# A change to a kernel

A Trainium2 kernel in raw Bass. Each change is traced through the code before it is run; then its result is given, and at the end why.

## The inputs

From the reference program:

~~~python
D_MODEL = 1024
BATCH = 1
SEQ = 256
DEPTH = 2
HEAD_DIM = 64
N_HEADS_A = 8
N_HEADS_B = 8
D_A = N_HEADS_A * HEAD_DIM
D_B = N_HEADS_B * HEAD_DIM
D_MIX = D_A + D_B
D_IN = 4 * D_A + 4 * D_B
SPLIT_POINTS = (D_A, 2 * D_A, 3 * D_A, 4 * D_A,
                4 * D_A + D_B, 4 * D_A + 2 * D_B, 4 * D_A + 3 * D_B)
DILATED_PATTERNS = ((128, 1), (512, 4), (2048, 16))
MOBA_BLOCK = 256
MOBA_TOPK = 3
MOBA_QCHUNK = 128
ROPE_THETA = 500000.0
ROPE_DIM = HEAD_DIM // 4
RMS_EPS = 1e-6
NEG_INF = -1e30
GRID_W = 64
CTX_LEN = 256
N_SUB = 3
D_FF = 2816
NA_HEADS = 8
NA_HEAD_DIM = 64
NA_KH = 8
NA_KW = 16
ML_HEADS = 4
ML_HEAD_DIM = 128
ML_CHUNK = 128
ROPE_THETA_2 = 10000.0
SG_CHUNK = 128
SG_WIDTH = 2048
SG_GROUPS = 8
NA_WIDTH = NA_HEADS * NA_HEAD_DIM
ML_WIDTH = ML_HEADS * ML_HEAD_DIM
MIX_WIDTH = NA_WIDTH + ML_WIDTH
N_GATES = 4 * ML_HEADS
P_EVEN = 3 * NA_WIDTH + 4 * ML_WIDTH + N_GATES
N_EVEN = (DEPTH + 1) // 2
N_ODD = DEPTH // 2
EPS = 1e-6
def setup_inputs(seed=0):
    out = dict(first_inputs(seed))
    for name, value in second_inputs(seed + 1).items():
        if name != "x":
            out[name + "_2"] = value
    return out
def setup_inputs(seed=0):
    import zlib
    import numpy as np
    out = dict(_drawn_inputs(seed))
    spreads = {}
    factors = {'pre_norm_gain': 3.022,
     'post_norm_gain': 3.651,
     'b_ada': 2.821,
     'b_mod_2': 2.726,
     'norm_g_2': 2.909,
     'na_rpb_2': 25.931,
     'ml_head_g_2': 22.818,
     'sg_ln_g_2': 8.0,
     'sg_ln_b_2': 41.68,
     'sg_b_s_2': 3.138}
    for name, (base, spread) in spreads.items():
        noise = np.random.default_rng([zlib.crc32(name.encode()), seed]).standard_normal(out[name].shape)
        drawn = base * np.exp(spread * noise) if base else spread * noise
        out[name] = jnp.asarray(drawn.astype(out[name].dtype))
    for name, factor in factors.items():
        out[name] = (out[name] * factor).astype(out[name].dtype)
    return out
~~~

## The kernel

This version passes the check below. Parts that the changes do not touch are left out, as marked.

~~~python
import itertools
from contextlib import ExitStack
import numpy as np
import concourse.bass as bass
from concourse import mybir
F32 = mybir.dt.float32
F32R = mybir.dt.float32r
I32 = mybir.dt.int32
ALU = mybir.AluOpType
ACT = mybir.ActivationFunctionType
AXX = mybir.AxisListType.X
D = 1024
FF = 2816
NEG = -1.0e30
CONST_COLS = dict(ident=128, ones=1, half=2, invf=8, fsel=2, acos=128, asin=128, ncm=64)
BLK_COLS = 768
MLM_COLS = 1024
def _offsets(cols):
    out, at = {}, 0
    for k, n in cols.items():
        out[k] = (at, n)
        at += n
    return out, at
CO, NCONST = _offsets(CONST_COLS)
VEC_COLS = dict(c=24, pre=16, ng=48, bs=8, gb=2)
VO, NVEC = _offsets(VEC_COLS)
def shape_constants():
    c = np.zeros((128, NCONST), np.float32)
    def put(name, a):
        o, n = CO[name]
        c[:a.shape[0], o:o + n] = a.reshape(a.shape[0], n)
    put("ident", np.eye(128, dtype=np.float32))
    put("ones", np.ones((128, 1), np.float32))
    put("half", np.full((128, 2), -0.5, np.float32))
    invf = np.power(np.float32(500000.0), -np.arange(0, 16, 2, dtype=np.float32) / np.float32(16)).astype(np.float32)
# ... lines 36 to 49 left out
    put("ncm", np.tile(np.where(inw, 0.0, 8 * NEG).astype(np.float32), (2, 1)))
# ... lines 51 to 64 left out
HALVES = [(0, 6), (6, 11)]
WHOLE = [(0, 11)]
class Queue:
    def __init__(self, sem):
        self.sem, self.n, self.items = sem, 0, []
    def op(self, fn, *after, inc=True):
        self.items.append((list(_flat(after)), fn, inc))
        if inc:
            self.n += 1
            return (self.sem, self.n)
        return None
    @property
    def last(self):
        return (self.sem, self.n)
    def run(self, eng):
        seen = {}
        for after, fn, inc in self.items:
# ... lines 82 to 91 left out
SEMS = {}
def _flat(x):
    for a in x:
        if a is None:
            continue
        if isinstance(a, tuple) and a and isinstance(a[0], str):
            yield a
        else:
            yield from _flat(a)
class Buf:
    def __init__(self, ap):
        self.ap, self.rel, self.busy = ap, [], False
class Ring:
    def __init__(self, bufs):
        self.bufs, self.i = bufs, 0
    def take(self):
        for _ in self.bufs:
            b = self.bufs[self.i % len(self.bufs)]
            self.i += 1
            if not b.busy:
                break
        assert not b.busy, "still in use"
        b.busy = True
        return b
def free(b, *tokens):
    b.rel, b.busy = list(_flat(tokens)), False
def build(nc, I, out):
    ctx = ExitStack()
    with ctx:
        SB0, SB1 = 16512, 229312
        ctx.enter_context(nc.sbuf_tensor("sb_all", [128, (SB1 - SB0) // 4], F32))
        place = [SB0]
        def sb(name, shape, dt=F32, at=None):
            n = (4 * int(np.prod(shape[1:])) + 31) // 32 * 32
            if at is None:
                at = place[0]
                place[0] += n
            assert at + n <= SB1, (name, at + n - SB1)
            return nc.alloc_sbuf_tensor_at("sb_" + name, shape, dt, offset=at)
        def sem(name):
            SEMS[name] = ctx.enter_context(nc.semaphore(name))
            return name
        SEMS.clear()
        PE, DV, AC, PO = (Queue(sem(n)) for n in ("s_pe", "s_dve", "s_act", "s_pool"))
        SP, AQ = Queue(sem("s_sp")), AC
        bank = [Buf(ctx.enter_context(nc.psum_tensor(f"bank{i}", [128, 512], F32))) for i in range(8)]
        ALLB, BA, BB = Ring(bank), Ring(bank[:4]), Ring(bank[4:])
        NSLOT = 7
        slots = []
        for i in range(NSLOT):
            s = Buf(sb(f"w{i}", [128, 2, 512]))
            s.sem, s.n = sem(f"s_w{i}"), 0
            slots.append(s)
        WR = Ring(slots)
        X = sb("X", [128, 2, D])
        XC = sb("XC", [128, 2, D])
        XN = sb("XN", [128, 2, D])
        hTh, hTl = (sb(f"hT{i}", [128, 8, 512], F32R) for i in "hl")
        hT = (hTh, hTl)
        SPL = []
        for i in range(4):
            b = Buf(None)
            b.h, b.l = (sb(f"sp{i}{x}", [128, 2, 512], F32R) for x in "hl")
            SPL.append(b)
        SPR = Ring(SPL)
        cst = sb("cst", [128, NCONST])
        vec = sb("vec", [128, NVEC])
        G = [Buf(sb(f"G{i}", [128, D])) for i in range(3)]
        acc = Ring([Buf(sb(f"acc{i}", [128, 512])) for i in range(4)])
        ball = sb("ball", [128, 512])
        PG = sb("PG", [128, D])
        SG = Ring([Buf(sb(f"sg{i}", [128, 512])) for i in range(2)])
        TM = Ring([Buf(sb(f"tm{i}", [128, 512])) for i in range(2)])
        sil = sb("sil", [128, 24])
        gbt = sb("gbt", [8, 2])
        mods = sb("mods", [128, 10, 2, 8])
        small = sb("small", [128, 160])
        posi = sb("posi", [128, 2], I32)
        sb_ssq = sb("ssq", [128, 2, 2])
        junk = sb("junk", [128, 128])
        ang, kk, rcs = (sb(x, [128, 2, 2, 8]) for x in ("ang", "kk", "rcs"))
        stats = [sb(f"stat{l}", [128, 8, 4]) for l in range(2)]
        st_, hs, nst, hr = sb("mlst", [128, 4, 24]), sb("mlhs", [128, 16]), sb("nast", [128, 8, 8]), sb("mlhr", [128, 8])
        sums = sb("sgsum", [128, 2, 8])
        arena_at = place[0]
        AW = (SB1 - arena_at) // 4
        arena = sb("arena", [128, AW])
        def C(name):
            o, n = CO[name]
            return cst[:, o:o + n]
        def V(name, a=0, b=None):
            o, n = VO[name]
            return vec[:, o + a:o + (n if b is None else b)]
        ident = C("ident")
        ones = C("ones").to_broadcast([128, 128])
        def carve(at, *dims):
            n = int(np.prod(dims))
            assert at + n <= AW, (at, n)
            v = arena[:, at:at + n]
            if len(dims) == 1:
                return v
            names = "abc"[:len(dims)]
            return v.rearrange(f"p ({' '.join(names)}) -> p {' '.join(names)}",
                               **{names[i]: dims[i] for i in range(1, len(dims))})
        more = []
        for i in range(13):
            b = Buf(sb(f"wx{i}", [128, 2, 512], at=arena_at + i * 4096))
            b.sem, b.n = sem(f"s_wx{i}"), 0
            more.append(b)
        WR.bufs = slots + more
        def load_small(q, pairs, name, *after):
            s = sem(name)
            for n, (o, i) in enumerate(pairs):
                q.op(lambda e, o=o, i=i: e.dma_start(o, i).then_inc(SEMS[s], 16), *(after if n == 0 else ()), inc=False)
            return (s, 16 * len(pairs))
        def stream(parts):
            s = WR.take()
            first = True
            for view, src in parts:
                o = view(s.ap)
                SP.op(lambda e, o=o, src=src, s=s: e.dma_start(o, src).then_inc(SEMS[s.sem], 16),
                      *(s.rel if first else ()), inc=False)
                s.n += 16
                first = False
            return s, (s.sem, s.n)
        def stream_row(w, k0, n0):
            src = w[k0 * 128:(k0 + 1) * 128, n0:n0 + 1024].rearrange("p (h n) -> p h n", h=2)
            return stream([(lambda ap: ap[:, :, :], src)])
        def plan():
            def tile(key, w, kc0, kc1, n0):
                for k0 in range(kc0, kc1, 2):
                    yield key, [(lambda ap: ap[:, :, :], w[k0 * 128:(k0 + 2) * 128, n0:n0 + 512].rearrange("(k p) n -> p k n", p=128))]
            def ffn_plan(l, f, parts):
                wi, wo = I["ffn_w_in"][l, f], I["ffn_w_out"][l, f]
                for b0, b1 in parts:
                    for s11 in range(b0, b1):
                        for k0 in range(0, 8, 2):
                            yield ("up", l, f, s11), [
                                (lambda ap, h=h: ap[:, :, h * 256:(h + 1) * 256],
                                 wi[k0 * 128:(k0 + 2) * 128, h * FF + s11 * 256:h * FF + s11 * 256 + 256]
                                 .rearrange("(k p) n -> p k n", p=128)) for h in range(2)]
                    for nh in range(2):
                        yield from tile(("down", l, f, b0, nh), wo, b0 * 2, b1 * 2, nh * 512)
# ... lines 235 to 261 left out
        LOOK, RAW = [3], 2
        def load_more():
            while len(raw) < RAW:
                t = next(todo, None)
                if t is None:
                    return
                nth[0] = nth[0] + 1 if t[0] == nth[1] else 0
                nth[1] = t[0]
                raw.append((t[0], nth[0], *stream(t[1])))
        def prime():
            load_more()
            while len(ahead) < LOOK[0] and raw and any(not b.busy for b in SPL):
                key, i, s, ld = raw.pop(0)
                u = SPR.take()
                r = s.ap[:, :, :]
                th = act(u.h[:, :, :], r, ACT.Copy, ld, u.rel)
                q = PO if at_end[0] else lo_on[0][i % len(lo_on[0])]
                tl = tt(u.l[:, :, :], r, u.h[:, :, :].bitcast(F32), ALU.subtract, th, q=q)
                free(s, tl)
                ahead.append((key, u, th, tl))
                load_more()
        def next_w(key):
            prime()
            got = ahead.pop(0)
            assert got[0] == key, (got[0], key)
            return got[1:]
        def mm(out, a, b, start, stop, *after, inc=False):
            return PE.op(lambda e: e.matmul(out, a, b, start=start, stop=stop), *after, inc=inc)
        def tr(out, a, *after, inc=False):
            p = a.shape[0]
            return PE.op(lambda e: e.transpose(out, a, ident[0:p, 0:p]), *after, inc=inc)
        def act(out, a, f, *after, **kw):
            return AC.op(lambda e: e.activation(out, a, f, **kw), *after)
        def tt(out, a, b, op, *after, q=None):
            return (q or DV).op(lambda e: e.tensor_tensor(out, a, b, op), *after)
        def ts(out, a, s1, s2, op0, op1, *after, q=None, **kw):
            if op1 is None:
                return (q or DV).op(lambda e: e.tensor_scalar(out, a, s1, None, op0, **kw), *after)
            return (q or DV).op(lambda e: e.tensor_scalar(out, a, s1, s2, op0, op1, **kw), *after)
        def stt(out, a, s, b, op0, op1, *after):
            return DV.op(lambda e: e.scalar_tensor_tensor(out=out, in0=a, scalar=s, in1=b, op0=op0, op1=op1), *after)
        def ttr(out, a, b, scale, op0, op1, accum, init, *after):
            return DV.op(lambda e: e.tensor_tensor_reduce(out=out, in0=a, in1=b, scale=scale, scalar=init,
                                                          op0=op0, op1=op1, accum_out=accum), *after)
        def cp(out, a, *after, q=None):
            q = q or DV
            if q is AC:
                return act(out, a, ACT.Copy, *after)
            return q.op(lambda e: e.tensor_copy(out, a), *after)
        turn = [0]
        def cp2(out, a, *after):
            turn[0] += 1
            return cp(out, a, *after, q=AC if turn[0] % 2 else DV)
        sm_at = [0]
        def sm(n):
            a = sm_at[0]
            sm_at[0] += n
            assert sm_at[0] <= 160, "small"
            return small[:, a:a + n]
        def rstd_of(r, ss, n, w, eps, *after):
            h = C("half")[:, 0:1].to_broadcast([128, w])
            t = ts(ss, ss, 1.0 / n, eps, ALU.mult, ALU.add, *after, q=PO)
            return tt(r, ss, h, ALU.pow, t, q=PO)
        def rstd_of_parts(r, parts, *after):
            t = stt(r, parts[:, :, 0], 1e-6, parts[:, :, 1], ALU.add, ALU.add, *after)
            return tt(r, r, C("half"), ALU.pow, t, q=PO)
        t_mem = PO.op(lambda e: e.memset(ball[:, :], 0.0))
        t_cst = load_small(SP, [(vec[:, :], I["vecs"][:, :]), (cst[:, :], I["consts"][:, :])], "s_cst")
        t_sil = act(sil[:, :], V("c"), ACT.Silu, t_cst)
        t_ball = load_small(PO, [(ball[0:48, :], I["ball"][:, :])], "s_ball", t_mem)
        rcos, rsin = rcs[:, 0, :, :], rcs[:, 1, :, :]
        def rope_tables():
            posf = sm(2)
            t = cp(posf, posi[:, :], [t_x, t_cst])
            for i in range(2):
                t = tt(ang[:, i, :, :], posf.unsqueeze(2).to_broadcast([128, 2, 8]),
                       C("invf").unsqueeze(1).to_broadcast([128, 2, 8]), ALU.mult, t)
            MAGIC = 12582912.0
            i2p = float(np.float32(1 / (2 * np.pi)))
            for i in range(2):
                t = ts(kk[:, i, :, :], ang[:, i, :, :], i2p, 0.25 * (1 - i), ALU.mult, ALU.add, t)
            t = ts(kk[:, :, :, :], kk[:, :, :, :], MAGIC, -MAGIC, ALU.add, ALU.add, t)
            c1 = 6.28125
            c2 = float(np.float32(np.round((2 * np.pi - c1) * 2 ** 20) / 2 ** 20))
            c3 = float(np.float32(2 * np.pi - c1 - c2))
            fl = lambda a: a.rearrange("p a b c -> p (a b c)")
            for cc in (c1, c2, c3):
                t = stt(fl(ang[:, :, :, :]), fl(kk[:, :, :, :]), -cc, fl(ang[:, :, :, :]), ALU.mult, ALU.add, t)
            t = ts(ang[:, 0, :, :], ang[:, 0, :, :], float(np.float32(np.pi / 2)), None, ALU.add, None, t)
            pi = float(np.nextafter(np.float32(np.pi), np.float32(0)))
            t = ts(fl(ang[:, :, :, :]), fl(ang[:, :, :, :]), pi, -pi, ALU.min, ALU.max, t)
            return act(fl(rcs[:, :, :, :]), fl(ang[:, :, :, :]), ACT.Sin, t)
        M = {}
        owed = []
        def mod_reduce(accs, tks, nh, targets, ring):
            todo = []
            for x, (ci, name, kind, extra) in enumerate(targets):
                a, tk = accs[x], tks[x]
                p = ring.take()
                if kind == "gate":
                    te = mm(p.ap[:, :], ones, a.ap[:, :], True, True, tk, p.rel, inc=True)
                else:
                    for c4 in range(4):
                        te = tr(p.ap[:, c4 * 128:(c4 + 1) * 128], a.ap[:, c4 * 128:(c4 + 1) * 128], tk, p.rel, inc=c4 == 3)
                free(a, te)
                todo.append((p, te, name, kind, extra))
            def evacuate():
                for p, te, name, kind, extra in todo:
                    if kind == "gate":
                        g, dep, mul = extra
                        o = g.ap[:, nh * 512:(nh + 1) * 512]
                        if mul is None:
                            tv = act(o, p.ap[:, :], ACT.Copy, te, g.rel, scale=dep)
                        else:
                            tv = tt(o, p.ap[:, :], mul[:, nh * 512:(nh + 1) * 512], ALU.mult, te, g.rel, dep)
                        free(p, tv)
                    else:
                        idx, gain = extra
                        o = mods[:, idx, 0 if kind == "shift" else 1, nh * 4:nh * 4 + 4]
                        i = p.ap[:, :].rearrange("p (c q) -> p c q", c=4)
                        tv = DV.op(lambda e, o=o, i=i: e.reduce_sum(o, i, axis=AXX), te)
                        free(p, tv)
                        if kind == "scale":
                            tv = stt(o, o, 1.0, gain[:, nh * 4:nh * 4 + 4], ALU.add, ALU.mult, tv)
                    M.setdefault(name, []).append(tv)
            return evacuate
        def settle(n=100):
            while owed and n:
                mod_reduce(*owed.pop(0), BB if any(not b.busy for b in BB.bufs) else BA)()
                n -= 1
        def vectors():
            out_ = []
            for l in range(2):
                n = f"a{l}"
                for i, t in enumerate(((0, n + "sh", "shift", (l, None)),
                                       (0, n + "sc", "scale", (l, V("pre", l * 8, l * 8 + 8))),
                                       (0, n + "gt", "gate", (G[l], "post", PG)))):
                    out_.append((I["w_ada"][l], i * 1024, l * 6 + i * 2, [t]))
            gi = {(0, 0): 2, (0, 1): 1, (0, 2): 2, (1, 0): 0, (1, 1): 1, (1, 2): 2}
            for l in range(2):
                for j in range(3):
# ... lines 403 to 405 left out
                    tg = [[(1, n + "sh", "shift", (2 + l * 3 + j, None))], [(1, n + "sc", "scale", (2 + l * 3 + j, gain))],
                          [(1, n + "gt", "gate", (G[gi[l, j]], half, None))]]
                    if l == 0 and j < 2:
                        tg[0].append((2, n + "xsh", "shift", (8 + j, None)))
                        tg[1].append((2, n + "xsc", "scale", (8 + j, gain)))
                    if l == 0 and j == 0:
                        tg[2].append((2, n + "xgt", "gate", (G[0], half, None)))
                    for i in range(3):
                        out_.append((I["w_mod"][l], (3 * j + i) * 1024, 12 + l * 18 + (3 * j + i) * 2, tg[i]))
            return out_[:5] + out_[6:8] + out_[5:6] + out_[8:]
        VECTORS = vectors()
        loads = ((w, k0, n0) for w, n0, _, _ in VECTORS[2:] for k0 in range(8))
        loaded = []
        def load_ahead(depth):
            while len(loaded) < depth:
                t = next(loads, None)
                if t is None:
                    return
                loaded.append(stream_row(*t))
        def first_loads():
            for nh in range(2):
                for k0 in range(0, 8, 2):
                    for w, n0, _, _ in VECTORS[:2]:
                        src = w[k0 * 128:(k0 + 2) * 128, n0 + nh * 512:n0 + nh * 512 + 512]
                        yield stream([(lambda ap: ap[:, :, :], src.rearrange("(k p) n -> p k n", p=128))])
        first = first_loads()
        def first_half(nh, got):
            accs, tks = [acc.take() for _ in range(2)], []
            for v in range(2):
                row = VECTORS[v][2] + nh
                tks.append(ts(accs[v].ap[:, :], ball[:, :], ident[:, row:row + 1], None, ALU.mult, None, accs[v].rel, t_ball,
                              t_cst))
            for k0 in range(0, 8, 2):
                tiles = [got.pop(0) for _ in range(2)]
                for k in range(2):
                    for v in range(2):
                        s, ld = tiles[v]
                        sc = sil[:, k0 + k:k0 + k + 1]
                        o = accs[v].ap[:, :]
                        tks[v] = stt(o, s.ap[:, k, :], sc, o, ALU.mult, ALU.add, ld, t_sil, tks[v])
                        if k == 1:
                            free(s, tks[v])
                yield
            for v in range(2):
                owed.append(([accs[v]], [tks[v]], nh, VECTORS[v][3]))
        def mod_all():
            for w, n0, row, targets in VECTORS[2:]:
                while any(t[2] == "gate" and t[3][0].busy for t in targets):
                    yield "wait"
                for x, t in enumerate(targets):
                    if t[2] == "gate":
                        t[3][0].busy = True
                        if t[3][1] == "post":
                            l = row // 6
                            assert l == 0 or "a0gt" in M
                            tp = load_small(AQ, [(PG[:, :], I["post_norm_gain"][l:l + 1, :].partition_broadcast(128))],
                                            f"s_pg{l}", M.get("a0gt"))
                            targets[x] = (*t[:3], (t[3][0], tp, PG))
                while sum(not b.busy for b in acc.bufs) < 2 * len(targets):
                    settle(1)
                accs, tks = {}, {}
                for nh in range(2):
                    for x in range(len(targets)):
                        a = accs[nh, x] = acc.take()
                        tks[nh, x] = ts(a.ap[:, :], ball[:, :], ident[:, row + nh:row + nh + 1], None, ALU.mult, None,
                                        a.rel, t_ball, t_cst)
                for k in range(8):
                    load_ahead(3)
                    s, ld = loaded.pop(0)
                    for x, (ci, *_) in enumerate(targets):
                        for nh in range(2):
                            o = accs[nh, x].ap[:, :]
                            sc = sil[:, ci * 8 + k:ci * 8 + k + 1]
                            tks[nh, x] = stt(o, s.ap[:, nh, :], sc, o, ALU.mult, ALU.add, ld, t_sil, tks[nh, x])
                            if nh == 1 and x == len(targets) - 1:
                                free(s, list(tks.values()))
                            yield
                for nh in range(2):
                    owed.append(([accs[nh, x] for x in range(len(targets))], [tks[nh, x] for x in range(len(targets))],
                                 nh, targets))
                if len(targets) == 2:
                    for _ in range(4):
                        yield
            settle()
            yield
        filler = mod_all()
        rate, credit = [0.0], [0.0]
        def tick(n=1):
            credit[0] += rate[0] * n
            while credit[0] >= 1:
                credit[0] -= 1
                next(filler, None)
        def pump(n):
            for _ in range(n):
                next(filler, None)
        def need(name):
            while len(M.get(name, ())) < 2:
                if any(name == t[1] for o in owed for t in o[3]):
                    settle(1)
                else:
                    assert next(filler, None) != "wait"
            return M[name]
        R = {"hT": [], "XN": [], "arena": [], "ssq": []}
        ssq = sb_ssq
        def square(src, j, nh, dep, q):
            c = slice(nh * 512, (nh + 1) * 512)
            o, i, a = XN[:, j, c], src[:, j, c], ssq[:, j, nh:nh + 1]
            if q is AC:
                return act(o, i, ACT.Square, dep, R["XN"], R["ssq"], accum_out=a, scale=1 / 32)
            return ttr(o, i, i, 1 / 1024, ALU.mult, ALU.add, a, 0.0, dep, R["XN"], R["ssq"])
        def norm_hT(*a, **kw):
            return drive(norm_steps(*a, **kw))
        def norm_steps(src, dep, idx, names, col0, squares=None, res=None):
# ... lines 519 to 534 left out
            if col0 == 0 and groups_ == 1:
                at_end[0] = True
                prime()
                at_end[0] = False
# ... lines 539 to 544 left out
            for group in groups:
# ... lines 546 to 559 left out
                for c2, p, t_ in banks:
                    b = SG.take()
                    tv = []
                    for h in range(2):
# ... lines 564 to 568 left out
                        else:
                            tv.append(act(o, i, ACT.Identity, t_, tsh, tsc, b.rel, scale=sc, bias=sh))
                    free(p, tv)
                    if c2 == 0:
                        t12 = []
                        for h in range(2):
                            o = b.ap[:, h * 256:h * 256 + 256]
                            c = (slice(None), h, slice(col0, col0 + 256))
                            t1 = cp(hTh[c], o, tv[h], R["hT"])
                            t12.append([t1, tt(hTl[c], o, hTh[c].bitcast(F32), ALU.subtract, t1, R["hT"])])
                        free(b, t12)
                        res += t12
# ... lines 581 to 585 left out
                    t1 = cp(hTh[c], tb, tv, R["hT"], q=AC if c2 % 2 else DV)
                    t2 = tt(hTl[c], tb, hTh[c].bitcast(F32), ALU.subtract, t1, R["hT"], q=PO if c2 % 2 else DV)
                    free(b, t1, t2)
                    res += [[t1, t2]] * 2
# ... lines 590 to 592 left out
        def transpose_tok(dst, src, nch, dep, rel, ring):
            res = []
            for c2 in range(nch // 2):
                p = ring.take()
                for h in range(2):
                    for j in range(2):
                        t_ = tr(p.ap[:, h * 256 + j * 128:h * 256 + j * 128 + 128],
                                src[:, j, (c2 * 2 + h) * 128:(c2 * 2 + h + 1) * 128], dep, p.rel, inc=h == 1 and j == 1)
                tv = cp2(dst[:, c2 * 2:c2 * 2 + 2, 0:256], p.ap[:, :].rearrange("p (a b) -> p a b", a=2), t_, rel)
                free(p, tv)
                res.append(tv)
            return res, t_
        def transpose_parts(dst, src, nch, dep, rel, ring):
            res = []
            for c2 in range(nch // 2):
# ... lines 608 to 613 left out
                pb = p.ap[:, :].rearrange("p (a b) -> p a b", a=2)
                t1 = act(dst[0][c], pb, ACT.Copy, t_, rel)
                t2 = tt(dst[1][c], pb, dst[0][c].bitcast(F32), ALU.subtract, t1, rel)
                free(p, t2)
                res += [[t1, t2]] * 2
            return res, t_
        def tok_unit(key, parts, kc0, at, banks, cols, dep, first, last, toks):
            u = next_w(key)
            tok_pair(u, parts, at, banks, cols, range(len(cols)), dep, first, last, toks)
            free(u[0], toks)
        def tok_pair(u, parts, at, banks, cols, which, dep, first, last, toks):
            u, wh, wl = u
            ah, al = parts
            for x in which:
                for k in range(2):
                    kc, fi = at + k, first and k == 0
                    o, c = banks[x].ap[:, :], slice(cols[x], cols[x] + 128)
                    mm(o, ah[:, kc, c], u.h[:, k, :], fi, False, wh, dep[kc], banks[x].rel if fi else None)
                    mm(o, ah[:, kc, c], u.l[:, k, :], False, False, wl)
                    toks[x] = mm(o, al[:, kc, c], u.h[:, k, :], False, last and k == 1, inc=k == 1)
        deferred = []
        def flush():
            while deferred:
                deferred.pop(0)()
# ... lines 638 to 651 left out
        def gemm_out(name, halves, ring, half_done=None):
            banks = [[ring.take() for _ in range(2)] for _ in range(2)]
            toks = [[None, None], [None, None]]
            for i, (kc0, parts, dep) in enumerate(halves):
                for nh in range(2):
                    for k0 in (0, 2):
# ... lines 658 to 668 left out
        def drive(gen, others=()):
            others = list(others)
            while True:
                try:
                    next(gen)
                except StopIteration as e:
                    return e.value
                for o in others:
                    next(o, None)
        def rest(gen):
            for _ in gen:
                pass
        def pairs_of(gen):
            for _ in gen:
                next(gen, None)
                yield
        def rope_half(tq, dep):
            v = tq.rearrange("p j (h d) -> p j h d", d=64)
            t1, t2 = v[:, :, :, 0:8], v[:, :, :, 8:16]
            co = rcos.unsqueeze(2).to_broadcast([128, 2, 8, 8])
            si = rsin.unsqueeze(2).to_broadcast([128, 2, 8, 8])
            b = TM.take()
            w = [b.ap[:, i * 128:(i + 1) * 128].rearrange("p (j h d) -> p j h d", j=2, h=8) for i in range(4)]
# ... lines 692 to 694 left out
            td = tt(w[3], t1, si, ALU.mult, dep)
            te = tt(t1, w[0], w[1], ALU.subtract, ta, tb, td)
            tf = tt(t2, w[2], w[3], ALU.add, tc_, td)
            free(b, te, tf)
            return [te, tf]
        def block1(l, xdep, sq=None):
            n = f"a{l}"
            if l == 0:
                th = []
                steps = norm_steps(X, xdep, l, n, 0, sq, th)
                start(steps)
                assert not any(b.busy for b in more)
                R["arena"] = [b.rel for b in more]
            else:
                th = norm_hT(X, xdep, l, n, 0, sq)
            a0 = R["arena"]
            blk = carve(0, 2, 384)
            tq = [Buf(carve(768 + i * 1024, 2, 512)) for i in range(2)]
            for b in tq:
                b.rel = list(_flat([a0]))
            TQ = Ring(tq)
# ... lines 716 to 722 left out
            PB = Ring([Buf(carve(o + i * 384, 384)) for i in range(3)])
            PT = Ring([Buf(carve(o + 1152 + i * 384, 384)) for i in range(3)])
# ... lines 725 to 727 left out
            T = {}
            def project(kind, g, ring=BA):
                banks, toks = yield from gemm_tok(ring, ("b1", l, kind, g), hT, (0, 128), 8, th)
                R["hT"] = [toks[1]]
                if kind in "qk":
# ... lines 733 to 738 left out
                    def post():
                        res, tl = transpose_tok(qT[g] if kind == "q" else kT[g], b.ap, 4, [tr2, tc], a0, BB)
                        free(b, tl)
                        T[kind, g] = res
                    deferred.append(post)
                else:
                    dst = vv[g] if kind == "v" else sg[g]
                    T[kind, g] = [act(dst[:, j, :], banks[j].ap[:, :], ACT.Copy if kind == "v" else ACT.Silu, toks[j], a0)
                                  for j in range(2)]
                    for j in range(2):
                        free(banks[j], T[kind, g][j])
                yield
            def attention(g):
                st = {}
                for i in range(8 + 3):
                    if i < 8:
                        h, pr, po = i, i // 2, 64 * (i % 2)
                        S = BB.take()
                        q, k = qT[g], kT[g]
                        mm(S.ap[:, 0:128], q[po:po + 64, pr, 0:128], k[po:po + 64, pr, 0:128], True, True,
                           T["q", g], T["k", g], S.rel)
                        T["s", g] = t_ = mm(S.ap[:, 128:384], q[po:po + 64, pr, 128:256], k[po:po + 64, pr, :], True, True, inc=True)
                        b = PB.take()
                        m, r = stat[:, i, 0:2], stat[:, i, 2:4]
# ... lines 763 to 766 left out
                        free(S, ta, tb)
                        ta = act(b.ap[:, 0:128], b.ap[:, 0:128], ACT.Exp, ta, scale=-1.0, bias=m[:, 0:1],
                                 accum_out=r[:, 0:1])
                        tb = act(b.ap[:, 128:384], b.ap[:, 128:384], ACT.Exp, tb, scale=-1.0, bias=m[:, 1:2],
# ... lines 771 to 806 left out
            def gated(g):
                c = slice(g * 512, (g + 1) * 512)
                return [tt(y[:, j, c], y[:, j, c], sg[g][:, j, :], ALU.mult, T["y", g], T["g", g][j]) for j in range(2)]
            def finish(g, ty):
                tyT[g], tl = transpose_parts(yT[g], y[:, :, g * 512:(g + 1) * 512], 4, ty, T["s", g], BB)
                R["XN"] = [tl]
# ... lines 813 to 836 left out
            AB = itertools.chain(A, Bt)
# ... lines 838 to 849 left out
            def half_done(nh, banks, toks):
                for j in range(2):
                    b = (SG if nh else TM).take()
                    tb4.append(b)
                    tsq.append(act(b.ap[:, :], banks[j].ap[:, :], ACT.Square, toks[j], b.rel,
                                   accum_out=ss[:, j * 2 + nh:j * 2 + nh + 1], scale=1 / 32))
                    tg[j, nh] = tt(b.ap[:, :], banks[j].ap[:, :], G[l].ap[:, nh * 512:(nh + 1) * 512], ALU.mult, tsq[-1],
                                   gt, b.rel)
                    free(banks[j], tg[j, nh])
            O = gemm_out(("b1o", l), [(0, yT[0], lambda: tyT[0]), (4, yT[1], lambda: tyT[1])], BA, half_done)
# ... lines 860 to 885 left out
        def context_norm():
            T_ctx.append((yield from norm_steps(XC, [t_xc, t_xc], 8, "m00x", 256)))
        def residuals(dst, banks, toks, nh, g, gdep, xdep, res, squares=True):
            c = slice(nh * 512, (nh + 1) * 512)
            tm, ta, sq = [TM.take(), TM.take()], [], []
# ... lines 891 to 973 left out
                def add(x, nh, banks, toks):
                    dst, _, _, _, g = streams[x]
                    sq.extend(residuals(dst, banks[2 * x:2 * x + 2], toks[2 * x:2 * x + 2], nh, g, tgt[x], [res[x], th],
                                        res[x], x == 0 and b1 == 11))
# ... lines 978 to 991 left out
                    def context_tail():
                        for i, u in enumerate(kept):
                            tok_pair(u, (gTh, gTl), 2 + 2 * i, banks, cols, (2, 3), tg, False, 4 + 2 * i == nch, toks)
                            free(u[0], toks)
                            prime()
                        add(1, nh, banks, toks)
                        R["arena"] = [PE.last]
                        free(streams[1][4], res[1])
                        return res[1]
# ... lines 1001 to 1004 left out
        def mixer_small():
            return carve(12288, 8, 16), carve(12800, 512)
        def even_mixer(xdep, sq):
# ... lines 1008 to 1014 left out
            def context_norm():
                for a, b in zip(thx, (yield from norm_steps(XC, cdep, 9, "m01x", 256))):
                    th.append([a, b])
# ... lines 1018 to 1020 left out
            def area(*dims):
                v = carve(at[0], *dims)
                at[0] += int(np.prod(dims))
                return v
# ... lines 1025 to 1032 left out
            U = Ring(SG.bufs + [Buf(PG[:, i * 512:(i + 1) * 512]) for i in range(2)])
            PT = TM
# ... lines 1035 to 1038 left out
            TQ = Ring([Buf(xcf[:, 0:1024].rearrange("p (a b) -> p a b", a=2))])
            y = XN
            T = {}
# ... lines 1042 to 1091 left out
                        def post(jj=jj, bv=bv, tc=tc, b=b):
                            res, tl = transpose_tok(dst[:, :, jj * 128:jj * 128 + 256], bv, 4, tc, a0, BB)
                            free(b, tl)
                            T[kind] += res
# ... lines 1096 to 1123 left out
            def scan(o, init, lo, back, dep):
                sl = slice(lo, lo + 256)
                f = (lambda ap: ap[:, sl][:, ::-1]) if back else (lambda ap: ap[:, sl])
                return DV.op(lambda e: e.tensor_tensor_scan(f(o), f(r_a), f(r_f), init, ALU.mult, ALU.add), dep)
# ... lines 1128 to 1144 left out
            def mlstm(h):
                S = [BB.take() for _ in range(2)]
# ... lines 1147 to 1173 left out
                fc = fcol.rearrange("p (j r) -> p r j", j=2)[:, 2 * h:2 * h + 2, :]
                te = [act(us[c].ap[:, :], us[c].ap[:, :], ACT.Exp, tn, bias=nm[:, c:c + 1]) for c in range(4)]
                t_ = tt(fl_.rearrange("p (d j) -> p d j", d=2), nm.rearrange("p (d j) -> p d j", d=2), fc, ALU.subtract, tn,
                        T["F"])
                tfl = act(fl_, fl_, ACT.Exp, t_)
                yield
                tp = []
                for c in range(4):
                    tp.append(ttr(us[c].ap[:, :], us[c].ap[:, :], S[c % 2].ap[:, :], float(np.float32(128 ** -0.5)),
                                  ALU.mult, ALU.add, den[:, c:c + 1], 0.0, te[c], s_))
                for j in range(2):
                    free(S[j], tp[j], tp[2 + j])
# ... lines 1186 to 1190 left out
                for j in range(2):
                    ta = act(us[j].ap[:, :], us[j].ap[:, :], ACT.Copy, t_, scale=rn[:, j:j + 1])
                    ta = stt(us[j].ap[:, :], us[2 + j].ap[:, :], rn[:, 2 + j:3 + j], us[j].ap[:, :], ALU.mult, ALU.add, ta)
                    free(us[2 + j], ta)
# ... lines 1195 to 1207 left out
                pv = BB.take()
                for j, (pt, tb) in enumerate(pts):
                    for x in range(4):
                        tb = mm(pv.ap[:, j * 128:(j + 1) * 128], pt.ap[:, x * 128:(x + 1) * 128],
                                mv[:, x, h * 128:(h + 1) * 128], x == 0, x == 3, tb, T["mv"], pv.rel, inc=x == 3)
                    free(pt, tb)
                yc = 512 + h * 128
                tc = []
                for j in range(2):
                    tc.append(cp(y[:, j, yc:yc + 128], pv.ap[:, j * 128:(j + 1) * 128], tb, R["XN"]))
                    tq_ = act(junk[:, :], y[:, j, yc:yc + 128], ACT.Square, tc[-1], AC.last,
                              accum_out=hs[:, j * 4 + h:j * 4 + h + 1])
                    tc.append(tq_)
# ... lines 1221 to 1223 left out
            def nattn():
                st = {}
                NU = Ring([Buf(carve(11776, 512)), Buf(carve(12288, 512))])
                NP = Ring([Buf(xcf[:, i * 512:(i + 1) * 512]) for i in range(2)])
# ... lines 1228 to 1231 left out
                def bias_load(h):
                    return load_small(SP, [(nb[h % 2].ap[ph * 64:ph * 64 + 64, :],
                                            I["na_rpb"][:, h, (1 - ph) * 64:(7 - ph) * 64]) for ph in range(2)],
                                      f"s_nb{h}", nb[h % 2].rel, cdep)
                def bias_scaled(h, t_):
                    b = nb[h % 2].ap.rearrange("p (a c) -> p a c", a=6)
                    return stt(b, b, 8.0, C("ncm").unsqueeze(1).to_broadcast([128, 6, 64]), ALU.mult, ALU.add, t_)
                tnext = bias_load(0)
                for i in range(18):
                    if i < 16:
                        h, j = i // 2, i % 2
                        pr, po = h // 2, 64 * (h % 2)
                        S = BB.take()
                        T["s", 0] = t_ = mm(S.ap[:, :], nqT[po:po + 64, pr, j * 128:(j + 1) * 128], nkT[po:po + 64, pr, :], True, True,
                                T["nq"], T["nk"], S.rel, inc=True)
                        if j == 0:
                            tnb = bias_scaled(h, tnext)
# ... lines 1249 to 1259 left out
                        ta = tt(q[:, 2:3], q[:, 0:1], q[:, 1:2], ALU.min, ta, tb)
                        ta = act(u.ap[:, :], u.ap[:, :], ACT.Exp, ta, tb, scale=-1.0, bias=q[:, 2:3], accum_out=q[:, 3:4])
                        st[i] = (u, q, ta)
                    if 1 <= i <= 16:
# ... lines 1264 to 1273 left out
                    if i >= 2:
# ... lines 1275 to 1277 left out
                        for x in range(4):
                            t_ = mm(p.ap[:, 0:64], pt.ap[:, x * 128:(x + 1) * 128], nv[:, x, h * 64:h * 64 + 64], x == 0,
                                    x == 3, tv, T["nv"], p.rel, inc=x == 3)
                        free(pt, t_)
# ... lines 1282 to 1284 left out
                    yield
            yT = [[sb(f"mxT{g}{x}", [128, 4, 256], F32R, at=arena_at + 4 * (g * 5120 + i * 1024))
                   for i, x in enumerate("hl")] for g in range(2)]
            tyT = {}
            def finish(g, ty):
                tyT[g], tl = transpose_parts(yT[g], y[:, :, g * 512:(g + 1) * 512], 4, ty, T["s", g], BB)
                R["XN"] = [tl]
# ... lines 1292 to 1336 left out
            def half_done(nh, banks, toks):
                sq.extend(residuals(X, banks, toks, nh, G[1], gt, [xdep, th], res))
            O = gemm_out(("mxo",), [(4, yT[1], lambda: tyT[1]), (0, yT[0], lambda: tyT[0])], BA, half_done)
            for _ in range(3):
# ... lines 1341 to 1345 left out
            for _ in range(4):
                next(O, None)
            rate[0] = 0
            drive(O)
            R["hT"] = [PE.last]
# ... lines 1351 to 1354 left out
        def spatial(xdep, sq):
            th = norm_hT(X, xdep, 6, "m11", 0, sq)
            a0 = R["arena"]
            uv = carve(0, 4, 2048)
            u, v = uv[:, 0:2, :], uv[:, 2:4, :]
            lg, lb = carve(8192, 2048), carve(10240, 2048)
            ws = carve(12288, 8, 128)
            umT = [sb(f"umT{x}", [128, 16, 256], F32R, at=arena_at + 4 * (4096 + i * 4096)) for i, x in enumerate("hl")]
            T = {}
            def project(n4, dst, acc_, others=()):
                banks, toks = drive(gemm_tok(BA, ("sg", n4), hT, (0, 128), 8, th), others)
                for j in range(2):
                    o = dst[:, j, (n4 % 4) * 512:(n4 % 4 + 1) * 512]
                    kw = dict(accum_out=sums[:, j, n4 % 4:n4 % 4 + 1]) if acc_ else {}
                    t_ = act(o, banks[j].ap[:, :], ACT.Gelu_apprx_tanh, toks[j], a0, **kw)
                    free(banks[j], t_)
                    T.setdefault(("v" if acc_ else "u", j), []).append(t_)
                R["hT"] = [toks[1]]
            project(4, v, True)
            tl = load_small(SP, [(ws, I["sg_w_s"]), (lg, I["sg_ln_g"].partition_broadcast(128)),
                                 (lb, I["sg_ln_b"].partition_broadcast(128))], "s_sg", a0)
            for n4 in range(5, 8):
                project(n4, v, True)
            tv = []
            def layer_norm():
# ... lines 1380 to 1385 left out
                for j in range(2):
                    q = sums[:, j, :]
                    t_ = act(xn_flat, v[:, j, :], ACT.Square, tm, R["XN"], bias=q[:, 5:6], accum_out=q[:, 6:7])
                    R["XN"] = [t_]
                    tr_.append(rstd_of(q[:, 7:8], q[:, 6:7], 2048, 1, 1e-6, t_))
# ... lines 1391 to 1404 left out
            for g in range(8):
                p = BB.take()
                c = slice(g * 256, g * 256 + 256)
                for j in range(2):
                    t_ = mm(p.ap[:, j * 256:j * 256 + 256], ws[:, g, :], v[:, j, c], True, True, tv, tl, p.rel, inc=j == 1)
                tj = []
                for j in range(2):
# ... lines 1412 to 1418 left out
            for nh in range(2):
                banks, toks = drive(gemm_tok(BA, ("sgo", nh), umT, (0, 128), 16, tT, 4 if nh else 0))
                sq += residuals(X, banks, toks, nh, G[1], gt, [xdep, th], res)
            free(G[1], res)
            R["arena"] = [PE.last, DV.last, AC.last]
            return res, sq
        xn_flat = XN[:, :, :].rearrange("p a b -> p (a b)")
        got = [next(first) for _ in range(3)]
        t_x = load_small(SP, [(X[:, :, :], I["x"].rearrange("(j p) d -> p j d", p=128)),
                              (posi[:, :], I["positions"][:, :]), (gbt[:, :], I["gbt"][:, :])], "s_x")
        got += [next(first) for _ in range(5)]
        load_more()
        got += list(first)
        WR.bufs = slots
        t_xc, t_rope = [], []
        def start(steps):
            half = first_half(0, got)
            next(half)
            next(half)
            next(steps)
            next(half)
            next(steps)
            next(steps)
            rest(half)
            settle()
            LOOK[0] = 2
            prime()
            next(steps)
            rest(first_half(1, got))
            LOOK[0] = 3
            lo_on[0] = [PO, PO, DV]
        def start_rest(steps):
            settle()
            rest(steps)
        xd, sq = [t_x, t_x], [square(X, j, nh, t_x, AC) for j in range(2) for nh in range(2)]
        for l in range(2):
            rate[0] = 2.0
            xd, sq = block1(l, xd, sq)
            lo_on[0] = [PO, DV]
        rate[0] = 1.4
        gw_, hg_ = mixer_small()
        t_gw = load_small(SP, [(gw_, I["mix_w_in"][:, 3584:3600].rearrange("(k p) n -> p k n", p=128)),
                               (hg_, I["ml_head_g"].partition_broadcast(128))], "s_gw", R["arena"])
        xd, sq = ffn(0, 0, "m00", [(X, xd, 2, "", G[2]), (XC, [t_xc, t_xc], 8, "x", G[0])], sq)
        rate[0] = 0.5
        xd, sq = even_mixer(xd, sq)
        rate[0] = 1.0
        tfg = load_small(SP, [(PG[:, :], I["final_g"].partition_broadcast(128))], "s_fg", R["arena"])
        xd, sq = ffn(0, 1, "m02", [(X, xd, 4, "", G[2])], sq)
        xd, sq = ffn(1, 0, "m10", [(X, xd, 5, "", G[0])], sq)
        xd, sq = spatial(xd, sq)
        xd, sq = ffn(1, 1, "m12", [(X, xd, 7, "", G[2])], sq)
        rest(filler)
        r = sm(2)
        t_ = rstd_of_parts(r, ssq, sq)
        s_out = sem("s_out")
        for j in range(2):
            tj = stt(XN[:, j, :], X[:, j, :], r[:, j:j + 1], PG[:, :], ALU.mult, ALU.mult, t_, tfg, sq)
            SP.op(lambda e, j=j: e.dma_start(out[j * 128:(j + 1) * 128, :], XN[:, j, :]).then_inc(SEMS[s_out], 16), tj,
                  inc=False)
        SP.op(lambda e: e.wait_ge(SEMS[s_out], 32), inc=False)
        block = ctx.enter_context(nc.Block())
        block.sync(SP.run)
        block.tensor(PE.run)
        block.vector(DV.run)
        block.scalar(AC.run)
        block.gpsimd(PO.run)
def kernel(**a):
    import concourse.bacc as bacc
    from concourse.bass_utils import run_bass_kernel_spmd
    a = {k: np.asarray(v) for k, v in a.items()}
    cols = lambda v: v.reshape(-1, 128).T
    vecs = np.zeros((128, NVEC), np.float32)
    def put(name, v):
        o, n = VO[name]
        vecs[:, o:o + n] = v
    put("c", np.concatenate([cols(a["c"]), cols(a["c_2"]), cols(a["c_ctx_2"])], axis=1))
    put("pre", cols(a["pre_norm_gain"]))
    put("ng", cols(a["norm_g_2"]))
    put("bs", a["sg_b_s_2"][0].T)
# ... lines 1499 to 1512 left out
    for k, v in arrays.items():
        v = np.ascontiguousarray(v)
        feed["in_" + k] = v
        ins[k] = nc.dram_tensor("in_" + k, v.shape, mybir.dt.from_np(v.dtype), kind="ExternalInput").ap()
    out = nc.dram_tensor("out_x", (256, D), F32, kind="ExternalOutput").ap()
# ... lines 1518 to 1521 left out
~~~

## The check

Each version is built for the chip and then run in the instruction-level simulator with its race detector on. The run must end, and the outputs must be finite and agree with the reference within bounds. A version can fail by a data race, a semaphore race, a deadlock, NaN or inf, wrong values, a read of memory that it has not written, or a refusal by the build. The simulator fills memory that was never written with NaN and refuses most reads of bytes that still belong to an earlier tile.

## Change 1, to the kernel above

~~~diff
--- before.py
+++ after.py
@@ -156,8 +156,14 @@
         SPR = Ring(SPL)
         cst = sb("cst", [128, NCONST])
         vec = sb("vec", [128, NVEC])
-        G = [Buf(sb(f"G{i}", [128, D])) for i in range(3)]
-        acc = Ring([Buf(sb(f"acc{i}", [128, 512])) for i in range(4)])
+        def both(name, n):
+            at = place[0]
+            b = Buf(sb(name, [128, n]))
+            b.r = sb(name + "r", [128, n], F32R, at=at)
+            return b
+        G = [both(f"G{i}", D) for i in range(3)]
+        acc = Ring([both(f"acc{i}", 512) for i in range(4)])
+        ones_r = sb("ones_r", [128, 1], F32R)
         ball = sb("ball", [128, 512])
         PG = sb("PG", [128, D])
         SG = Ring([Buf(sb(f"sg{i}", [128, 512])) for i in range(2)])
@@ -183,7 +189,6 @@
             o, n = VO[name]
             return vec[:, o + a:o + (n if b is None else b)]
         ident = C("ident")
-        ones = C("ones").to_broadcast([128, 128])
         def carve(at, *dims):
             n = int(np.prod(dims))
             assert at + n <= AW, (at, n)
@@ -328,6 +333,7 @@
         t_mem = PO.op(lambda e: e.memset(ball[:, :], 0.0))
         t_cst = load_small(SP, [(vec[:, :], I["vecs"][:, :]), (cst[:, :], I["consts"][:, :])], "s_cst")
         t_sil = act(sil[:, :], V("c"), ACT.Silu, t_cst)
+        t_one = act(ones_r[:, :], C("ones"), ACT.Copy, t_cst)
         t_ball = load_small(PO, [(ball[0:48, :], I["ball"][:, :])], "s_ball", t_mem)
         rcos, rsin = rcs[:, 0, :, :], rcs[:, 1, :, :]
         def rope_tables():
@@ -359,7 +365,8 @@
                 a, tk = accs[x], tks[x]
                 p = ring.take()
                 if kind == "gate":
-                    te = mm(p.ap[:, :], ones, a.ap[:, :], True, True, tk, p.rel, inc=True)
+                    mm(p.ap[:, :], ones_r[:, :].to_broadcast([128, 128]), extra[0].r[:, nh * 512:(nh + 1) * 512], True, False, tk, t_one, p.rel)
+                    te = mm(p.ap[:, :], ones_r[:, :].to_broadcast([128, 128]), a.r[:, :], False, True, inc=True)
                 else:
                     for c4 in range(4):
                         te = tr(p.ap[:, c4 * 128:(c4 + 1) * 128], a.ap[:, c4 * 128:(c4 + 1) * 128], tk, p.rel, inc=c4 == 3)
@@ -480,6 +487,16 @@
                             if nh == 1 and x == len(targets) - 1:
                                 free(s, list(tks.values()))
                             yield
+                gates = [(x, t[3][0], nh) for x, t in enumerate(targets) if t[2] == "gate" for nh in range(2)]
+                th = {}
+                for x, g, nh in gates:
+                    th[nh, x] = act(g.r[:, nh * 512:(nh + 1) * 512], accs[nh, x].ap[:, :], ACT.Copy, tks[nh, x], g.rel)
+                if gates:
+                    yield
+                for x, g, nh in gates:
+                    a = accs[nh, x]
+                    tks[nh, x] = tt(a.r[:, :], a.ap[:, :], g.r[:, nh * 512:(nh + 1) * 512].bitcast(F32), ALU.subtract,
+                                   th[nh, x])
                 for nh in range(2):
                     owed.append(([accs[nh, x] for x in range(len(targets))], [tks[nh, x] for x in range(len(targets))],
                                  nh, targets))
@@ -1452,7 +1469,7 @@
             rest(steps)
         xd, sq = [t_x, t_x], [square(X, j, nh, t_x, AC) for j in range(2) for nh in range(2)]
         for l in range(2):
-            rate[0] = 2.0
+            rate[0] = 1.8
             xd, sq = block1(l, xd, sq)
             lo_on[0] = [PO, DV]
         rate[0] = 1.4
@@ -1462,7 +1479,7 @@
         xd, sq = ffn(0, 0, "m00", [(X, xd, 2, "", G[2]), (XC, [t_xc, t_xc], 8, "x", G[0])], sq)
         rate[0] = 0.5
         xd, sq = even_mixer(xd, sq)
-        rate[0] = 1.0
+        rate[0] = 1.15
         tfg = load_small(SP, [(PG[:, :], I["final_g"].partition_broadcast(128))], "s_fg", R["arena"])
         xd, sq = ffn(0, 1, "m02", [(X, xd, 4, "", G[2])], sq)
         xd, sq = ffn(1, 0, "m10", [(X, xd, 5, "", G[0])], sq)
~~~

### Trace

1. The hunks in order.
- a. `both` allocates each `G` and `acc` buffer under two names at one address: F32 `sb_G0`, F32R `sb_G0r`; likewise `sb_acc0`, `sb_acc0r`. Adds `ones_r` [128,1] F32R.
- b. Removes the F32 `ones` view.
- c. `t_one`: ScalarE copies `C("ones")` into `ones_r`; one more `s_act` increment.
- d. Gate reduction: one matmul becomes two F32R matmuls in bank `p`, over `g.r` half `nh` and `a.r`.
- e. `mod_all`: ScalarE writes the high part into `g.r`, one `yield`, VectorE writes the low part into `a.r`.
- f. Pacing: 2.0 to 1.8, 1.0 to 1.15.

2. Space. With `at=` given, `sb` does not advance `place[0]`, so `.r` overlays the F32 tensor. `ones_r` takes (4+31)//32*32 = 32 bytes. Can `arena` lose them? In bytes from 16512: slots 7×4096 = 28672; X, XC, XN 24576; hT 32768; SPL 8×4096 = 32768; cst 461×4 → 1856; vec 98×4 → 416; G 12288; acc 8192; ones_r 32; ball 2048; PG 4096; SG and TM 8192; sil 96, gbt 32, mods 640, small 640, posi 32, ssq 32, junk 512, ang/kk/rcs 384, stats 256, st_ 384, hs 64, nst 256, hr 32, sums 64 = 3424. Sum 159328, so `arena_at` = 175840, leaving 53472 bytes, AW = 13368. Largest printed uses: `more` 13×4096 = 53248, `carve(12800, 512)` and `carve(12288, 8, 128)` end at word 13312. Both fit by 224 bytes. Carves in attention and ffn are left out.

3. `ones_r`. Written once by `t_one`, after `t_cst`. Its only readers are the two matmuls; the first waits on `t_one`. The second carries no wait, and the Trainium skill, "PSUM — Partial Sum Buffer", states that matmuls start and complete in program order. `ones_r` has ScalarE as its producer with an F32R output. No printed line still uses `ones`; `gate_sums` and other left-out parts cannot be checked for it.

4. High part. For `a0gt`, g = G[0]: `th[0,0]` writes `g.r[:, 0:512]`, `th[1,0]` writes `g.r[:, 512:1024]`. Each waits on `tks[nh, x]`, the eighth `stt` into that accumulator, and on `g.rel`. Is `g.rel` current? The loop `while any(t[2] == "gate" and t[3][0].busy ...)` holds the vector back until `free(G[..], res)` has set it. Earlier readers of G are thereby covered. For `m00gt` with `xgt`, gates are (0,G[2],0), (0,G[2],1), (1,G[0],0), (1,G[0],1): four acts, four distinct regions, four accumulators.

5. Low part. `tt(a.r, a.ap, g.r.bitcast(F32), subtract, th[nh, x])` runs in place, element for element, both inputs starting at partition 0. It waits on `th`, which waited on the last `stt`, so the VectorE read-after-write and the overwrite of what ScalarE read are both ordered. `tks[nh, x]` is replaced before `owed.append`. `free(s, list(tks.values()))` copied the old tokens earlier, so weight slots are unaffected. A target list is all gates or none, so shift and scale transposes still read `a.ap` unmodified.

6. Matmuls. The first has `start=True`, waits `tk`, `t_one`, `p.rel`; `tk` implies `th`. The second has `start=False, stop=True, inc=True` on the same 128×512 region, one bank, emitted adjacently on PE. Its bits are set by the first, so it adds. Result: sum over partitions of hi + lo, equal to the old sum up to the rounding of lo, a second-order term. `free(a, te)` covers the last reader of `a.r`.

7. Evacuation overwrites `g.ap[:, nh half]`, the bytes holding hi. Readers of hi: the `tt` and the first matmul. `tv` waits on `te`, which completes after the first matmul, which waited on `tk`. The nh=0 evacuation writes columns 0..511 while the nh=1 matmul reads 512..1023, disjoint. Next use of the accumulator: `ts(a.ap, ball, ...)` waits on `a.rel` = `te`. Ordered throughout.

8. Deadlock among the new instructions? `th` waits on tokens already emitted. Every token exists before its waiter is emitted, and each queue runs in emission order, so no cycle can form. Python side: between the new `yield` and `owed.append`, `need` finds the name not owed and calls `next(filler)`, which returns None. Changed rates move where `settle` takes banks; `ring.take()` asserts on a busy ring, and `tick` ignores a "wait" yield. The `need` assertion fires if a needed vector sits behind a busy gate, which follows from vector order, not rate. Whether a bank is free at each new point depends on left-out loops.

9. Pacing and `PG`. `tfg` loads `final_g` into `PG` after `even_mixer`; `a1gt` used `PG` long before, being needed in `block1(1)`. No shift there. The `ssq`, `mods` writes are unchanged.

10. Two names on one address. Reads against the last writer's name:
- `act(g.r, accs.ap)`: reads `sb_accN`, last written as `sb_accN`.
- `tt`: reads `sb_accN` and `sb_GNr` (written by `th` under that name), writes `sb_accNr`.
- matmuls: read `sb_GNr` and `sb_accNr`, each just written under that name.
- evacuation writes `sb_GN` half; later readers `G[l].ap[:, nh half]` wait on `M` tokens for both halves.
- next `ts` writes `sb_accN` fully before the `stt` reads it.
Does the in-place `tt` read bytes that have changed owner? Its read of `sb_accN` belongs to the same instruction as the write to `sb_accNr`, and precedes it per element. Between the nh=0 evacuation (writing `sb_GN`) and the nh=1 matmul (reading `sb_GNr` second half) ownership differs only by half; those bytes were last written as `sb_GNr`. Per byte, each of these reads matches its writer.

11. Operand legality. Both matmul operands are F32R, K=128, N=512, output F32 in PSUM. The stationary operand `ones_r.to_broadcast([128,128])` has column step 0 and is now F32R. The Trainium skill does not say whether an F32R stationary operand may have step 0; "TensorE: Matmul & The Clock Gate" lists a column-step range for fast weight load that includes 0. Producers: `g.r` by ScalarE and `a.r` by VectorE write an F32R output directly before the matmul reads them. But the same bytes are also written by F32 instructions under the other name (`ts`, `stt`, evacuation). A builder check on F32R producers would see only F32R writers under `sb_GNr` and `sb_accNr`, because the alias is a separate tensor. This remains the least settled point.

12. Weighing. No printed line gives a certain fault. Space fits (step 2), the accumulation group is sound (step 6), and all new accesses are ordered (steps 4 to 7). The riskiest new access is the evacuation overwriting hi in `g.ap` while `g.r` is read; it is closed by `te` in `act(o, p.ap[:, :], ACT.Copy, te, g.rel, scale=dep)` and `tt(..., te, g.rel, dep)`. Possible faults, in order of meeting: a build refusal of the broadcast F32R stationary operand or a ring assertion from new pacing; then a refused read across the aliases. The version is expected to pass.

Verdict before the run: it passes the check (chance of passing: 70 in 100).

### Result

The version passed the check.

## Why change 1 passed

A near version read memory that it had not written, or went out of bounds:

~~~text
RuntimeError: Attempt to read data for sbuf tensor sb_G0_71 (id: 29) accessed memory that's potentially conflicting with
  - sb_G0r_72 (line 130, 
~~~

From that version to this one:

~~~diff
--- before.py
+++ after.py
@@ -496,5 +496,6 @@
                 for x, g, nh in gates:
                     a = accs[nh, x]
-                    tks[nh, x] = tt(a.r[:, :], a.ap[:, :], g.ap[:, nh * 512:(nh + 1) * 512], ALU.subtract, th[nh, x])
+                    tks[nh, x] = tt(a.r[:, :], a.ap[:, :], g.r[:, nh * 512:(nh + 1) * 512].bitcast(F32), ALU.subtract,
+                                   th[nh, x])
                 for nh in range(2):
                     owed.append(([accs[nh, x] for x in range(len(targets))], [tks[nh, x] for x in range(len(targets))],
~~~

The change gives every `G` and `acc` buffer two names at one address (`both`), and the risk lies in reading bytes under the name that did not write them. The rule, taken from the check and the message: the simulator refuses most reads of bytes that last belonged to another tensor. The high part is written by `act(g.r[:, nh * 512:(nh + 1) * 512], accs[nh, x].ap[:, :], ACT.Copy, ...)`, so those bytes belong to `sb_G0r`. The subtraction reads them as `g.r[:, nh * 512:(nh + 1) * 512].bitcast(F32)`: the same tensor, viewed as F32.

The near version read `g.ap[:, nh * 512:(nh + 1) * 512]` there, and its message names this pair of tensors: a read of `sb_G0_71` conflicting with `sb_G0r_72`. The instruction is likely the `tt` for `a0gt`, the first gate, which uses `G[0]`. The address and the wait on `th[nh, x]` are identical in both versions, so the near version's refusal concerns names, not order.

Elsewhere each read follows a write under its own name: the matmuls read `g.r` and `a.r`, the evacuation rewrites `g.ap` after `te`, and `ts` rewrites `a.ap` after `a.rel`. A step-0 F32R stationary operand on a chip: not run.

The trace in hindsight. Step 10 decided it: it matched the reads it lists to the name of their last writer, including the `tt` read of `sb_GNr`, the line on which the near version failed. Step 3 names `gate_sums`, which no printed line contains. Step 2 recounts: 159328, 175840, 53472 bytes, AW 13368, 224 bytes spare.

The result settles, for build and simulator only, the broadcast F32R stationary operand and the F32 writers under the alias (step 11), the ring assertions under the new rates (step 8), and any remaining use of `ones` (step 3). Steps 2, 3, 4 (where `G[0]` and `G[2]` are freed), 8, 9 and 10 (the waits of later `G` readers) rested partly on left-out lines.

To carry over. When a change overlays an F32R tensor on an F32 tensor at the same SBUF address, list for each read the name under which those bytes were last written; a read as the other dtype goes through `.bitcast` of the writer's tensor, since the simulator refuses most reads under the other name.
